# A change to a kernel

A Trainium2 kernel in Tile. Each change is traced through the code before it is run; then its result is given, and at the end why.

## The inputs

From the reference program:

~~~python
D_MODEL = 1024
BATCH = 1
SEQ = 256
DEPTH = 2
DEC_BATCH = 8
DEC_SEQ = 1
PAST_LEN = 256
PAGE_SIZE = 128
HEAD_DIM = 64
MIX_WIDTH = D_MODEL
A_HEADS = (MIX_WIDTH // 2) // HEAD_DIM
A_WIDTH = A_HEADS * HEAD_DIM
B_WIDTH = MIX_WIDTH - A_WIDTH
B_GROUPS = 4
B_GROUP_DIM = B_WIDTH // B_GROUPS
CHUNK = 128
MOBA_BLOCK = 256
MOBA_TOPK = 3
ROPE_THETA = 500000.0
ROPE_DIMS = HEAD_DIM // 4
C_HEADS = (MIX_WIDTH // 2) // HEAD_DIM
C_WIDTH = C_HEADS * HEAD_DIM
D_WIDTH = MIX_WIDTH - C_WIDTH
POOL_WINDOWS = (2, 4, 8, 16)
POOL_GROUPS = len(POOL_WINDOWS)
POOL_GROUP_DIM = D_WIDTH // POOL_GROUPS
POOL_STATE = max(POOL_WINDOWS) - 1
Q_BLOCK = 128
D_FF = ((8 * D_MODEL // 3 + 255) // 256) * 256
CONV_W = 3
EPS = 1e-6
kernel_name = "moba_gmlp_stickbreaking_pool_convffn_step"
~~~

The reference program's inputs, by name, type and shape:

~~~text
x_prompt: float32 [1, 256, 1024]
x_sample: float32 [8, 1, 1024]
cache_l0_kv: float32 [20, 128, 2, 8, 64]
cache_l1_kv: float32 [20, 128, 2, 8, 64]
page_table: int32 [8, 2]
state_l1_pool: float32 [8, 15, 512]
state_ffn_conv: float32 [2, 8, 2, 2816]
l0_norm: float32 [1024]
l0_w_in: float32 [1024, 2560]
l0_sgu_gain: float32 [512]
l0_sgu_w: float32 [4, 128, 128]
l0_sgu_b: float32 [4, 128]
l0_w_out: float32 [1024, 1024]
l1_norm: float32 [1024]
l1_w_in: float32 [1024, 2048]
l1_pool_w: float32 [4, 128, 128]
l1_pool_scale: float32 [512]
l1_w_out: float32 [1024, 1024]
ffn_norm: float32 [2, 1024]
ffn_w_gate: float32 [2, 1024, 2816]
ffn_w_up: float32 [2, 1024, 2816]
ffn_conv_w: float32 [2, 3, 2816]
ffn_conv_b: float32 [2, 2816]
ffn_w_down: float32 [2, 2816, 1024]
final_norm: float32 [1024]
~~~

## The kernel

This version passes the check below. Parts that the changes do not touch are left out, as marked.

~~~python
from contextlib import ExitStack
import numpy as np
import concourse.bass as bass
import concourse.tile as tile
from concourse import mybir
from concourse._compat import with_exitstack
F32 = mybir.dt.float32
F32R = mybir.dt.float32r
BF16 = mybir.dt.bfloat16
I32 = mybir.dt.int32
AF = mybir.ActivationFunctionType
ALU = mybir.AluOpType
AX = mybir.AxisListType
PSUM = bass.MemoryType.PSUM
P = 128
D = 1024
KD = D // P
SEQ = 256
NS = 8
T = SEQ + NS
HD = 64
NH = 8
PAST = 256
PAGE = 128
NPG = PAST // PAGE
NPHYS = 20
DFF = 2816
NF = DFF // P
EPS = 1e-6
MMB = 4
KQ = 5
WARM = 18
TW = 272
TF = 80
TG = ((0, TF), (TF, T))
YD = ((0, 0, 4), (0, 4, 8), (1, 0, 2), (1, 2, 4), (1, 6, 8), (1, 4, 6))
NEG = -1e30
SCALE = HD ** -0.5
POOLW = (2, 4, 8, 16)
NST = 15
def _split_order(ms, ks, group):
    half = len(ks) // 2
    out = []
    head, rest = ms[:group], ms[group:]
    for part in (ks[:half], ks[half:]):
        for m in head:
            out += [(m, k) for k in part]
    for m in rest:
        out += [(m, k) for k in ks]
    return out
OPEN = (KD - 2) * NF + 14
# ... lines 52 to 72 left out
_PHASES = _phases()
_NB = sum(len(o) for _, o in _PHASES)
AHEAD = _NB - KD * NF + OPEN
C8 = 6
_CHUNKS = [8] * C8 + [16] * ((_NB - 8 * C8) // 16)
assert sum(_CHUNKS) == _NB
_COLS = {"in0": {"q": 0, "k": 4, "v": 8, "bu": 12, "bv": 16}, "in1": {"q": 0, "k": 4, "v": 8, "u": 12}}
def _pack_weights(w_in0, w_out0, w_in1, w_out1, gate, up, down):
    def blocks(w):
        kt, mt = w.shape[0] // P, w.shape[1] // P
        return w.reshape(kt, P, mt, P).transpose(2, 0, 1, 3).reshape(mt * kt, P, P), kt
# ... lines 84 to 108 left out
_FIRST = [((0, 2), (0, 1)), ((2, 4), (1, 1)), ((4, 8), (1, 2)), ((8, 12), (2, 3)), ((12, 16), (3, 4)), ((0, 0), (4, 5)), ((0, 0), (5, 8))]
def _first_cols(i):
    (b, e), (m, n) = _FIRST[i]
    return (KD if i == 0 else 0), (e - b) * P, (n - m) * T
def _pack_first(gain, x, chunks):
    w = np.concatenate([c.reshape(P, -1) for c in chunks[:2]], 1)
    rows = []
    for i, ((b, e), (m, n)) in enumerate(_FIRST):
        rows.append(np.concatenate(([gain] if i == 0 else []) + [w[:, b * P:e * P], x[:, m:n].reshape(P, -1)], 1).reshape(-1))
    return np.concatenate(rows)
_VEC = {}
def _vec_layout():
    o = 0
    for n, w in (("n1", 8), ("f0", 8), ("f1", 8), ("fin", 8), ("sg", 4), ("ps", 4),
                 ("cw", 2 * 3 * NF), ("cb", 2 * NF), ("w00", 4), ("b00", 4)):
        _VEC[n] = (o, w)
        o += w
    return o
_NVEC = _vec_layout()
_CST = {}
def _consts():
    f = np.float32
    parts = []
    def add(name, a):
        full = np.zeros((P, a.shape[1]), f)
        full[: a.shape[0]] = a
        _CST[name] = (sum(x.shape[1] for x in parts), a.shape[1])
        parts.append(full)
# ... lines 137 to 141 left out
    C, S = np.ones((P, T), f), np.zeros((P, T), f)
# ... lines 143 to 147 left out
    _EDGE = np.zeros((P, 384), f)
    _EDGE[r[1:], r[1:]], _EDGE[r, 2 * P + r] = 1, 1
    _ROPE = np.ascontiguousarray(np.concatenate([C, S], 1))
# ... lines 151 to 157 left out
    add("icnt", np.concatenate([np.tile((f(1) / np.minimum(np.arange(16) + 1, w).astype(f))[None, :], (P, 1)) for w in POOLW], 1))
    return np.ascontiguousarray(np.concatenate(parts, 1))
_CST_ARR = _consts()
_INS = [
# ... lines 162 to 166 left out
_OUTS = [
# ... lines 168 to 172 left out
def tile_decoder_step(ctx: ExitStack, tc: tile.TileContext, a):
# ... lines 174 to 178 left out
        def keep(i):
            return tc.keep_in_program_order(i) if fixed[0] else i
        def matmul(self, *x, **k):
            return self.keep(nc.tensor.matmul(*x, **k))
        def transpose(self, *x, **k):
            return self.keep(nc.tensor.transpose(*x, **k))
    pe = TensorE()
    con = ctx.enter_context(tc.tile_pool(name="con", bufs=1))
    rawp = ctx.enter_context(tc.tile_pool(name="rawp", bufs=3))
    wsp = ctx.enter_context(tc.tile_pool(name="wsp", bufs=4))
    up = ctx.enter_context(tc.tile_pool(name="up", bufs=24))
    pp = ctx.enter_context(tc.tile_pool(name="pp", bufs=6))
    sm = ctx.enter_context(tc.tile_pool(name="sm", bufs=3))
    psm = ctx.enter_context(tc.tile_pool(name="psm", bufs=MMB, space=PSUM))
    psa = ctx.enter_context(tc.tile_pool(name="psa", bufs=8 - MMB, space=PSUM))
    def f4(name, shape=(P, 4, T), dt=F32):
        return up.tile(list(shape), dt, tag="u", name=name)
    def mv(name):
        return [f4(f"{name}_{x}", (P, 4, TW), F32R) for x in "hl"]
    def hl(tiles, k):
        return tiles[k // 4][0][:, k % 4, :T], tiles[k // 4][1][:, k % 4, :T]
    def at(name):
        return psa.tile([P, 512], F32, tag="at", name=name)
    X = con.tile([P, KD, T], F32, name="X")
    VEC = con.tile([P, _NVEC], F32, name="VEC")
    CST = con.tile([P, _CST_ARR.shape[1]], F32, name="CST")
    PT = con.tile([1, NS * NPG], I32, name="PT")
    con.tile([P, 24], F32, name="room")
    CSTATE = con.tile([P, 2, 2, NF, NS], F32, name="CSTATE")
    C0 = con.tile([P, 2, NF, NS], F32, name="C0")
    PALL = con.tile([P, 4, NS, 16], F32, name="PALL")
    def mmb(name):
        return psm.tile([P, 512], F32, tag="mm", name=name)
    def vec(n):
        o, w = _VEC[n]
        return VEC[:, o:o + w]
    def cst(n):
        o, w = _CST[n]
        return CST[:, o:o + w]
# ... lines 218 to 224 left out
    NT = _NB // 8
    raws, splits = {}, {}
    issued = [None]
    def late(dst, src):
        issued[0] = tc.keep_in_program_order(nc.sync.dma_start(dst, src))
    def behind(i, j):
        tc.add_manual_dep(i.ins, j.ins.name, mybir.DependencyInfo(mybir.DependencyClass.NoSync, mybir.DependencyReason.DATA), reason="order")
    def wtiles(tt):
        return [wsp.tile([P, 8 * P], F32R, tag=f"w{x}", name=f"w{x}{tt}") for x in "hl"]
    def raw(ci):
        if ci not in raws:
            n = _CHUNKS[ci] * P
            r = f4(f"raw{ci}", (P, n)) if ci < C8 else rawp.tile([P, n], F32, tag="raw", name=f"raw{ci}")
            o = (coff[ci] - 16) * P * P
            raws[ci] = r
            src = a["w"][o:o + P * n].rearrange("(p f) -> p f", p=P)
            for e in range(0, n, n // 2 if ci == 2 else n):
                d = slice(e, e + (n // 2 if ci == 2 else n))
                late(r[:, d], src[:, d])
        return raws[ci]
    LOOK, ahead = 3, {}
    pos = [0]
    def split(t):
        for tt in range(len(splits), min(t + (2 if t == 3 else LOOK), NT - 1) + 1):
            ci = chunk_of[tt]
            for c in range(ci, min(ci + 3, len(_CHUNKS))):
                raw(c)
            o = (tt * 8 - coff[ci]) * P
            src = raws[ci][:, o:o + 8 * P]
            h, l = splits[tt] = wtiles(tt)
            for i, j in zip((s.activation(h, src, AF.Copy), v.tensor_tensor(l, src, h.bitcast(F32), ALU.subtract)), ahead.pop(tt, ())):
                behind(i, j)
        return splits[t]
    spare = (32, 40)
    four = []
    inner = {}
    opened = {}
    def within(i, j):
        for f in inner.pop((i, j), ()):
            f()
    def run(order, rhs, evac, hooks=None):
        hooks = sorted((hooks or {}).items())
        n = 0
        seen, left, ps = {}, {}, {}
        for m, k in order:
            left[m] = left.get(m, 0) + 1
        for m, k in order:
            i = pos[0]
            pos[0] += 1
            h, l = split(i // 8)
            c = (i % 8) * P
            if m not in ps:
                ps[m] = opened[m] = at(f"mm{i}") if i in spare else psm.tile([P, 512], F32, tag="mm", name=f"mm{i}")
                first = True
            else:
                first = False
            left[m] -= 1
            o = ps[m][:, :T]
            xh, xl = rhs(m, k)
            free = i >= AHEAD and m == ("o", KD - 1)
            pe.matmul(o, h[:, c:c + P], xh, start=first, stop=False, skip_group_check=free)
            if i < 4 * KD:
                four.append((o, h[:, c:c + P], l[:, c:c + P], xh, xl, m if left[m] == 0 else None))
                if len(four) == 4:
                    if i == 3:
                        turns = ((2, 0), (2, 1), (4, 0), (4, 1), (4, 2), (4, 3), (2, 2), (2, 3))
                    else:
                        turns = [(x, f) for x in ((4, 2) if i // 4 in (KQ - 1, KQ + 1, KQ + 2) else (2, 4)) for f in range(4)]
                    for j, (x, f) in enumerate(turns):
                        b, wh, wl, xh, xl, d = four[f]
                        pe.matmul(b, wl if x == 2 else wh, xh if x == 2 else xl, start=False, stop=d is not None and j > 3)
                    for b, _, _, _, _, d in four:
                        if d is not None:
                            evac(d, b)
                    four.clear()
            else:
                within(i, 0)
                pe.matmul(o, h[:, c:c + P], xl, start=False, stop=False, skip_group_check=free)
                within(i, 1)
                pe.matmul(o, l[:, c:c + P], xh, start=False, stop=left[m] == 0, skip_group_check=free)
                if left[m] == 0:
                    evac(m, o)
            n += 1
            while hooks and n >= round(8 * (hooks[0][0] + 1)):
                for f in hooks.pop(0)[1]:
                    f()
    orders = dict(_PHASES)
    regs = []
    def page_regs(n):
        i = len(regs)
        loads, vals = nc.values_load_multi_w_load_instructions(PT[0:1, i:i + n], [mybir.EngineType.SP], min_val=0, max_val=NPHYS - 1)
        for x in loads:
            behind(x, issued[0])
        regs.extend(vals)
    CS = f4("ropecs", (P, 2, T))
    first, o = [], 0
    for i in range(len(_FIRST)):
        g_, w_, x_ = _first_cols(i)
        n = g_ + w_ + x_
        r = f4(f"xw{i}", (P, n))
        tc.keep_in_program_order((s if i == 1 else nc.sync).dma_start(r, a["xw"][o:o + P * n].rearrange("(p f) -> p f", p=P)))
        o += P * n
        first.append((r[:, :g_], r[:, g_:g_ + w_], r[:, g_ + w_:].rearrange("p (m t) -> p m t", t=T)))
        if i == 5:
            raw(2)
    tc.keep_in_program_order(s.dma_start(PT, a["pt"]))
    for c in (3, 4, 5):
        raw(c)
    page_regs(2)
    late(CS, a["rope"].rearrange("p (c t) -> p c t", c=2))
    page_regs(2)
    raw(6)
    page_regs(2)
    late(CST, a["cst"])
    page_regs(2)
    raw(7)
    page_regs(2)
    late(VEC, a["vec"])
    page_regs(6)
    GAIN = first[0][0]
    xin = [x[:, i, :] for _, _, x in first for i in range(x.shape[1])]
    tc.keep_in_program_order(s.preload_act_table_set("natural_log_exp_and_others"))
    warm = nc.const_aps.tensor(1.0, [P, 256], BF16)
    pw = at("warm")
    for i in range(WARM):
        tc.keep_in_program_order(pe.matmul(pw[:, :256], warm[:, :P], warm, start=i == 0, stop=i == WARM - 1))
    ident = cst("ident")
    ones = con.tile([P, P], F32, name="ones")
    v.memset(ones, 1.0)
    onesr = con.tile([P, P], F32R, name="onesr")
    g.tensor_copy(onesr, ones)
    epst = con.tile([P, 1], F32, name="epst")
    v.memset(epst, EPS)
    def operand_tile(dst, m, src, gain, pin=False):
        h, l = dst[0][:, m % 4, :T], dst[1][:, m % 4, :T]
        i = s.activation(h, src, AF.Copy, scale=gain)
        j = v.scalar_tensor_tensor(l, src, gain, h.bitcast(F32), ALU.mult, ALU.subtract)
        if pin:
            tc.keep_in_program_order(i)
            tc.keep_in_program_order(j)
    class Norm:
        def __init__(self, name, two=False):
            self.name, self.two, self.last = name, two, []
            self.acc = None
            self.seeded = False
        def seed(self, x):
            self.acc, self.seeded = x, True
        def add(self, m, src=None):
            q = sm.tile([P, T], F32, tag="sq", name=f"sq_{self.name}{m}")
            i = s.activation(q, X[:, m, :] if src is None else src, AF.Square)
            if src is not None:
                tc.keep_in_program_order(i)
            if m == KD - 1 and self.two:
                self.last.append(q)
            elif self.acc is None:
                self.acc = q
            elif m == (0 if self.seeded else 1):
                n = sm.tile([P, T], F32, tag="acc", name=f"acc_{self.name}", bufs=2)
                g.tensor_tensor(n, self.acc, q, ALU.add)
                self.acc = n
            else:
                g.tensor_tensor(self.acc, self.acc, q, ALU.add)
        def finish(self, pin=False, cut=False, inv=False):
            if not cut:
                return rstd_of([self.acc] + self.last, 1.0 / D, self.name, pin, eps=not self.seeded)
            return rstd_of(cut_sum(self.acc, self.name), 1.0 / D, self.name, pin, w=onesr, inv=inv)
    cast = [None]
    def cut_sum(x, name, pin=False):
        if name in ("f0", "n1", "f1"):
            h, l = [pp.tile([P, 384], F32R, tag="p", name=f"acc{c}_{name}")[:, o:o + T] for c, o in (("h", 24), ("l", 16))]
        else:
            h, l = [sm.tile([P, T], F32R, tag="rz", name=f"acc{c}_{name}", bufs=4) for c in "hl"]
        cast[0] = s.activation(h, x, AF.Copy)
        if pin:
            tc.keep_in_program_order(cast[0])
        g.tensor_tensor(l, x, h.bitcast(F32), ALU.subtract)
        return [h, l]
    def rstd_of(parts, scale, name, pin=False, bank=None, w=None, inv=False, eps=True):
        p = (bank or at)(f"ns_{name}")
        for i, x in enumerate(parts):
            mm = pe.matmul(p[:, :T], ones if w is None else w, x, start=i == 0, stop=i == len(parts) - 1)
            if pin:
                tc.keep_in_program_order(mm)
        R = sm.tile([P, T], F32, tag="R", name=f"R_{name}", bufs=2)
        if inv:
            L = sm.tile([P, T], F32, tag="rinv", name=f"L_{name}", bufs=1)
            s.activation(L, p[:, :T], AF.Ln, bias=epst, scale=scale)
            s.activation(R, L, AF.Exp, scale=-0.5)
            last[0] = s.activation(L, L, AF.Exp, scale=0.5)
            return R, L
        return rstd_from(p, scale, name, eps, R)
    def rstd_from(p, scale, name, eps=True, R=None):
        if R is None:
            R = sm.tile([P, T], F32, tag="R", name=f"R_{name}", bufs=2)
        s.activation(R, p[:, :T], AF.Ln, bias=epst if eps else 0.0, scale=scale)
        last[0] = s.activation(R, R, AF.Exp, scale=-0.5)
        return R
    last = [None]
    def halves(h, l, src, pin=False):
        i = s.activation(h, src, AF.Copy)
        if pin:
            tc.keep_in_program_order(i)
        v.tensor_tensor(l, src, h.bitcast(F32), ALU.subtract)
    def page_list(cache, name):
        tiles, todo = [], []
        def load(i):
            if i % NPG == 0:
                tiles.append(f4(f"{name}_{i}", (P, NPG, 512)))
            late(tiles[i // NPG][:, i % NPG, :], cache[bass.ds(regs[i], 1), :, :].rearrange("o p f -> (o p) f"))
        return tiles, [lambda i=i: load(i) for i in range(NS * NPG)]
    def drip_of(todo, n):
        def f():
            for _ in range(min(n, len(todo))):
                todo.pop(0)()
        return f
    def sample_z(name):
        qz = f4(f"qz_{name}", (P, 4, NS, 32))
        g.memset(qz, 0.0)
        return qz
    def sample_q(qz, q4, copy):
        flat = qz.rearrange("p t s c -> p t (s c)")
        for c in range(2):
            b = 64 * c
            copy(flat[b:b + 64, :, c::34], q4[b:b + 64, :, SEQ:T])
        return qz
    def sample_score(ps, qz, kt, seqs):
        for sq in seqs:
            for t in range(4):
                pe.matmul(ps[32 * t:32 * t + 32, :PAST].rearrange("p (g k) -> p g k", g=NPG), qz[:, t, sq, :],
                          kt[sq][:, :, t * P:(t + 1) * P], start=sq == 0, stop=sq == NS - 1, skip_group_check=True)
    def to_pz(src, fn):
        for pg in range(NPG):
            x = src[:, pg * P:(pg + 1) * P].rearrange("p (t x) -> p t x", x=32)[:, :, :2 * NS].rearrange("p t (s c) -> p t s c", c=2)
            for gr in range(2):
                s.activation(PZ[:, pg, 4 * gr:4 * gr + 4, NH * gr:NH * gr + NH].rearrange("p s (t c) -> p t s c", c=2), x[:, :, 4 * gr:4 * gr + 4], fn)
    def sample_av(st, pz, vtiles, name):
        pv = at(f"pv_{name}")
        for gr in range(2):
            for pg in range(NPG):
                for j in range(4):
                    sq = 4 * gr + j
                    pe.matmul(pv[32 * j:32 * j + 32, :], pz[:, pg, sq, :], vtiles[sq][:, pg, :],
                              start=gr + pg == 0, stop=gr + pg == NPG, skip_group_check=True)
        s.activation(st["msk"], pv, AF.Copy)
    def sample_out(msk, name):
        out = []
        ps = [at(f"po_{name}{r}") for r in range(2)]
        for t in range(4):
            for r, po in enumerate(ps):
                o, a0 = (HF - 2) * t, r * HF
                pe.transpose(po[:, o:o + HF], msk[a0:a0 + HF, t * P:(t + 1) * P], ident[a0:a0 + HF, a0:a0 + HF])
        for r, po in enumerate(ps):
            for c in range(2):
                out.append((64 * c, r, po[64 * c:64 * c + 64, c:c + 4 * HF:NH].rearrange("p (t s g) -> p t s g", t=4, s=2)[:, :, :, 0:2]))
        return out
    def of_half(x, r):
        return x.rearrange("p t (g r s) -> p t r s g", g=2, r=2)[:, :, r]
    PZ = con.tile([P, NPG, NS, 32], F32, name="PZ")
    g.memset(PZ, 0.0)
    qz0 = sample_z("l0")
    HF = P // 2
    def turn(blocks, name, bank=None):
        ps = [(bank or at)(f"{name}_{r}") for r in range(2)]
        for i, x in enumerate(blocks):
            for r, p in enumerate(ps):
                a0 = r * HF
                pe.transpose(p[:, i * HF:(i + 1) * HF], x[a0:a0 + HF, :], ident[a0:a0 + HF, a0:a0 + HF])
        return ps
    def v_turn(vt, src, ts, name, bank=None, e=None):
        n = len(ts)
        ps = turn([src[:, t, kb * P:(kb + 1) * P] for kb in range(2) for t in ts], f"vtp_{name}{ts[0]}", bank)
        for r, p in enumerate(ps):
            d, x = vt.rearrange("p b (t r d) -> p b t r d", r=2, d=HF)[:, :, ts[0]:ts[0] + n, r, :], p[:, :2 * n * HF].rearrange("p (b t d) -> p b t d", b=2, t=n)
            v.tensor_copy(d, x) if (e[r] if isinstance(e, tuple) else e) is v else s.activation(d, x, AF.Copy)
    def p_turn(dst, ws, name, pin=False, e=None, after=None):
        ps = turn([w[:, i * P:(i + 1) * P] for w in ws for i in range(3)], name)
        for r, p in enumerate(ps):
            d, x = dst.rearrange("p h (i r d) -> p (h i) r d", r=2, d=HF)[:, :, r, :], p[:, :6 * HF].rearrange("p (x d) -> p x d", d=HF)
            i = v.tensor_copy(d, x) if e is v else s.activation(d, x, AF.Copy)
            if pin:
                tc.keep_in_program_order(i)
            if after is not None:
                behind(i, after)
    def av(pav, vt, w, h):
        o = pav[64 * (h % 2):64 * (h % 2) + 64, :SEQ]
        pe.matmul(o, vt[:, 0, h * HD:(h + 1) * HD], w[:, :SEQ], start=True, stop=False)
        pe.matmul(o[:, P:], vt[:, 1, h * HD:(h + 1) * HD], w[:, SEQ:], start=False, stop=True)
    def gelu_set():
        tc.keep_in_program_order(s.preload_act_table_set("gelu_apprx_tanh_and_others"))
    def sigmoid_set():
        tc.keep_in_program_order(s.preload_act_table_set("sigmoid_and_others"))
    def lnexp():
        tc.keep_in_program_order(s.preload_act_table_set("natural_log_exp_and_others"))
    class Hooks(dict):
        def at(self, n, f, *args):
            self.setdefault(n, []).append(lambda: f(*args))
    def conv_prep(l):
        cw = vec("cw")
        w = lambda i: cw[:, (l * 3 + i) * NF:(l * 3 + i + 1) * NF].unsqueeze(2).to_broadcast([P, NF, NS])
        t = sm.tile([P, NF, NS], F32, tag="cprep", name=f"cprep{l}", bufs=1)
        g.tensor_tensor(C0[:, l], CSTATE[:, l, 0], w(0), ALU.mult)
        g.tensor_tensor(t, CSTATE[:, l, 1], w(1), ALU.mult)
        g.tensor_tensor(C0[:, l], C0[:, l], t, ALU.add)
        nc.sync.dma_start(a[f"cs{l}"], CSTATE[:, l, 1])
    def ffn(l, xg, R, down_evac, hooks=None):
        cw, cb = vec("cw"), vec("cb")
        wc = lambda i, j: cw[:, (l * 3 + i) * NF + j:(l * 3 + i) * NF + j + 1]
        cvo = sm.tile([P, NF, 10], F32, tag="cvo", name=f"cvo{l}", bufs=1)
        act = [mv(f"a{l}_{i}") for i in range((NF + 3) // 4)]
        half = {}
        def evac(m, o):
            n, j = m
            if n == "g":
                wk = f4(f"wk{l}_{j}", (P, 2, T))
                C = wk[:, 0, :]
                G = wk[:, 1, :]
                i = v.tensor_tensor(G, o, R, ALU.mult)
                if j < 1:
                    tc.keep_in_program_order(i)
                s.activation(C, G, AF.Identity, scale=wc(2, j), bias=cb[:, l * NF + j:l * NF + j + 1])
                v.scalar_tensor_tensor(C[:, 1:SEQ], G[:, 0:SEQ - 1], wc(1, j), C[:, 1:SEQ], ALU.mult, ALU.add)
                v.scalar_tensor_tensor(C[:, 2:SEQ], G[:, 0:SEQ - 2], wc(0, j), C[:, 2:SEQ], ALU.mult, ALU.add)
                v.tensor_tensor(C[:, SEQ:T], C[:, SEQ:T], C0[:, l, j, :], ALU.add)
                s.activation(cvo[:, j, :], G[:, SEQ - 2:T], AF.Copy)
                s.activation(C, C, AF.Gelu_apprx_tanh)
                half[j] = wk
            else:
                wk = half.pop(j)
                C, A = wk[:, 0, :], wk[:, 1, :]
                v.tensor_tensor(A, o, C, ALU.mult)
                halves(*hl(act, j), A)
                if j >= NF - 2:
                    halves(*hl(act, j + 2), A)
        run(orders[f"ff{l}"], lambda m, k: hl(xg, k), evac)
        nc.sync.dma_start(a[f"cv{l}"], cvo)
        lnexp()
        run(orders[f"dn{l}"], lambda m, k: hl(act, k), down_evac, hooks)
    def residual(gain, name, operand=True, R=None, plain=False):
        xg = [mv(f"xg_{name}{i}") for i in range(2)] if operand else None
        nrm = Norm(name, not operand)
        def evac(m, o):
            m = m[1]
            if R is not None and not plain:
                z = sm.tile([P, T], F32, tag="rz", name=f"z_{name}{m}", bufs=4)
                v.tensor_tensor(z, o, R, ALU.mult)
                o = z
            if plain and m == KD - 1:
                end(o)
                return
            v.tensor_tensor(X[:, m, :], X[:, m, :], o, ALU.add)
            if operand:
                operand_tile(xg[m // 4], m, X[:, m, :], gain[:, m:m + 1])
            nrm.add(m)
            if not operand:
                s.activation(X[:, m, :], X[:, m, :], AF.Copy, scale=gain[:, m:m + 1])
        return xg, nrm, evac
    def pick(xg):
        return lambda m, k: hl(xg, k)
    def sub(ph, names):
        return [(m, k) for m, k in orders[ph] if m[0] in names]
    xg = [mv(f"xg_0{i}") for i in range(2)]
    nrm = Norm("n0")
    sqw = [f4(f"sqw{i}") for i in range(2)]
    def square(m):
        tc.keep_in_program_order(s.activation(sqw[m // 4][:, m % 4, :], xin[m], AF.Square))
    for tt in range(2):
        splits[tt] = wtiles(tt)
    def part(i, eng):
        (b, e), _ = _FIRST[i]
        h, l = [w[:, (b % 8) * P:(b % 8) * P + (e - b) * P] for w in splits[b // 8]]
        src = first[i][1]
        tc.keep_in_program_order(s.activation(h, src, AF.Copy) if eng is s else v.tensor_copy(h, src))
        return lambda: tc.keep_in_program_order(v.tensor_tensor(l, src, h.bitcast(F32), ALU.subtract))
    def whole(tt, cut=(0, 8)):
        if tt not in splits:
            splits[tt] = wtiles(tt)
        c = slice(cut[0] * P, cut[1] * P)
        h, l = [x[:, c] for x in splits[tt]]
        ci = chunk_of[tt]
        o = (tt * 8 - coff[ci]) * P
        src = raws[ci][:, o + c.start:o + c.stop]
        tc.keep_in_program_order(s.activation(h, src, AF.Copy))
        tc.keep_in_program_order(v.tensor_tensor(l, src, h.bitcast(F32), ALU.subtract))
    def operand(m):
        operand_tile(xg[m // 4], m, xin[m], GAIN[:, m:m + 1], pin=True)
    part(0, v)()
    operand(0)
    part(1, s)()
    for m in range(1, 4):
        part(m + 1, v if m == 3 else s)()
        operand(m)
        for i in ((), (0,), (1, 2), ())[m]:
            square(i)
    operand(4)
    whole(2, (0, 4))
    square(3)
    operand(5)
    whole(2, (4, 8))
    operand(6)
    operand(7)
    whole(3)
    whole(4)
    for m in range(4, KD):
        square(m)
    add = lambda o, x, y: tc.keep_in_program_order(v.tensor_tensor(o, x, y, ALU.add))
    add(sqw[0], sqw[0], sqw[1])
    add(sqw[0][:, 0:2, :], sqw[0][:, 0:2, :], sqw[0][:, 2:4, :])
    add(sqw[0][:, 0, :], sqw[0][:, 0, :], sqw[0][:, 1, :])
    x0 = cut_sum(sqw[0][:, 0, :], "n0", pin=True)
    whole(5)
    whole(6)
    rope = f4("rope")
    R0, held = [], []
    def norm0():
        p = at("ns_n0")
        def one(i):
            tc.keep_in_program_order(pe.matmul(p[:, :T], onesr, x0[i], start=i == 0, stop=i == 1))
        blk(38, one, 0)
        blk(39, one, 1)
        blk(39, lambda: root0(p))
    def root0(p):
        R = rstd_from(p, 1.0 / D, "n0")
        R0.append(R)
        for m, o in held:
            tc.keep_in_program_order(in0_evac(m, o))
        for i in range(2):
            tc.keep_in_program_order(v.tensor_tensor(rope[:, i, :], CS[:, i, :], R, ALU.mult))
    maskb0 = con.tile([P, 384], BF16, name="maskb0")
    g.memset(maskb0[:, P:SEQ], 0.0)
    def masks():
        for b in (0, SEQ):
            tc.keep_in_program_order(s.activation(maskb0[:, b:b + P], cst("m0"), AF.Copy))
    q4, k4, v4 = f4("q4"), f4("k4"), f4("v4")
    bv4, bu4 = f4("bv4"), f4("bu4")
    shuf = [(i ^ 8) if i < 16 else i for i in range(32)]
    def in0_evac(m, o):
        n, t = m
        if not R0:
            held.append((m, o))
            return
        if n in "qk":
            d = (q4 if n == "q" else k4)[:, t, :]
            z = sm.tile([P, T], F32, tag="rz", name=f"rz_{n}{t}", bufs=4)
            v.stream_shuffle(z, o, shuf)
            if n == "q":
                v.scalar_tensor_tensor(d, o, SCALE, rope[:, 0, :], ALU.mult, ALU.mult)
            else:
                v.tensor_tensor(d, o, rope[:, 0, :], ALU.mult)
            if n == "q":
                v.scalar_tensor_tensor(z, z, SCALE, rope[:, 1, :], ALU.mult, ALU.mult)
            else:
                v.tensor_tensor(z, z, rope[:, 1, :], ALU.mult)
            v.tensor_tensor(d, d, z, ALU.add)
        else:
            return v.tensor_tensor({"v": v4, "bv": bv4, "bu": bu4}[n][:, t, :], o, R0[0], ALU.mult)
    ktiles, kload = page_list(a["kt0"], "K0")
    vtiles, vload = page_list(a["vp0"], "V0")
    st0 = {}
    vt = f4("vt0", (P, 2, 512))
    catA, catB = mv("catA0"), mv("catB0")
    def heads(t):
        return [(q4[b:b + 64, t, :], k4[b:b + 64, t, :]) for b in (0, 64)]
    def s_qk(t):
        pss, hd = [at(f"S0_{2 * t + i}") for i in range(2)], heads(t)
        for ps, (qh, kh) in zip(pss, hd):
            tc.keep_in_program_order(pe.matmul(ps[:, 0:P], qh[:, 0:P], kh[:, 0:P], start=True, stop=False, skip_group_check=True))
        for ps, (qh, kh) in zip(pss, hd):
            tc.keep_in_program_order(pe.matmul(ps[:, P:384], qh[:, P:SEQ], kh[:, 0:SEQ], start=False, stop=True, skip_group_check=True))
        for i, ps in enumerate(pss):
            s_soft(2 * t + i, ps)
    def s_soft(h, ps):
        st = sm.tile([P, 4], F32, tag="st", name=f"st0_{h}")
        pr = pp.tile([P, 384], F32, tag="p", name=f"p0_{h}")
        for i, c in enumerate((slice(0, P), slice(P, 384))):
            v.tensor_tensor_reduce(out=pr[:, c], in0=ps[:, c], in1=maskb0[:, c], scale=-1.0, scalar=-NEG, op0=ALU.add, op1=ALU.min, accum_out=st[:, i:i + 1])
        for i, c in enumerate((slice(0, P), slice(P, 384))):
            e = s.activation(pr[:, c], pr[:, c], AF.Exp, bias=st[:, i:i + 1], scale=-1.0, accum_out=st[:, 2 + i:3 + i])
            st0["exp", h, i] = e
        i = v.reciprocal(st[:, 2:4], st[:, 2:4])
        if h > 5:
            behind(i, st0["sum"])
        v.tensor_scalar(pr[:, 0:P], pr[:, 0:P], st[:, 2:3], None, ALU.mult)
        s.activation(pr[:, P:384], pr[:, P:384], AF.Copy, scale=st[:, 3:4])
        st0["p", h] = pr
    def s_tr(t):
        pT = st0["pT", t] = f4(f"pT0_{t}", (P, 2, 384))
        p_turn(pT, [st0.pop(("p", 2 * t + i)) for i in range(2)], f"pt0_{t}", e=v if t > 1 else s, after=cast[0] if t == 1 else None)
    def s_av(t):
        w = st0.pop(("pT", t))
        pav = at(f"pav0_{t}")
        for hh in range(2):
            av(pav, vt, w[:, hh, :], 2 * t + hh)
        halves(catA[0][:, t, :SEQ], catA[1][:, t, :SEQ], pav[:, :SEQ])
    L1 = PAST + 1
    def sm_soft():
        own = sm.tile([P, 4, 32], F32, tag="own", name="own", bufs=1)
        g.memset(own, 0.0)
        for c in range(2):
            b = 64 * c
            v.tensor_tensor(own[b:b + 64, :, c:2 * NS:2], q4[b:b + 64, :, SEQ:T], k4[b:b + 64, :, SEQ:T], ALU.mult)
        pS = st0["sc"]
        for t in range(4):
            pe.matmul(pS[32 * t:32 * t + 32, PAST:L1], own[:, t, :], ones[:, 0:1], start=True, stop=True, skip_group_check=True)
        st = sm.tile([P, 2], F32, tag="sts", name="sts", bufs=1)
        v.tensor_reduce(st[:, 0:1], pS[:, :L1], AX.X, ALU.max, negate=True)
        pr = pp.tile([P, L1], F32, tag="p", name="psamp")
        s.activation(pr, pS[:, :L1], AF.Exp, bias=st[:, 0:1], accum_out=st[:, 1:2])
        v.reciprocal(st[:, 1:2], st[:, 1:2])
        v.tensor_scalar(pr, pr, st[:, 1:2], None, ALU.mult)
        ow = sm.tile([P, 4 * NS], F32, tag="ow", name="ow", bufs=1)
        v.tensor_scalar(ow, cst("sm"), pr[:, PAST:L1], None, ALU.mult)
        st0["ps"], st0["ow"] = pr, ow
    def sm_tr():
        pr = st0["ps"]
        pP = mmb("pP")
        for pg in range(NPG):
            pe.transpose(pP[:, pg * P:(pg + 1) * P], pr[:, pg * P:(pg + 1) * P], ident)
        to_pz(pP, AF.Copy)
        pO = mmb("pO")
        pe.matmul(pO[:, :4 * NS], cst("hs"), st0["ow"], start=True, stop=True)
        ob = sm.tile([P, 4, NS], F32, tag="ob", name="ob", bufs=1)
        s.activation(ob, pO[:, :4 * NS].rearrange("p (t s) -> p t s", s=NS), AF.Copy)
        st0["ob"] = ob
        st0["msk"] = f4("msk0", (P, 512))
    def sm_out():
        osam = sm.tile([P, 4, NS], F32, tag="osam", name="osam", bufs=1)
        v.tensor_tensor(osam, st0["ob"], v4[:, :, SEQ:T], ALU.mult)
        for b, r, po in sample_out(st0["msk"], "l0"):
            o = of_half(osam[b:b + 64], r)
            v.tensor_tensor(o, o, po, ALU.add)
        halves(catA[0][:, :, SEQ:T], catA[1][:, :, SEQ:T], osam)
    sguc = f4("sguc", (P, 2, 4, P))
    def sgu_load():
        late(sguc[:, 0], a["sguw"].rearrange("p (g t) -> p g t", t=P))
        late(sguc[:, 1], a["sgub"].rearrange("p (g t) -> p g t", t=P))
    def sgu_mask():
        tril = sm.tile([P, P], F32, tag="tril", name="tril", bufs=1)
        tc.keep_in_program_order(v.tensor_scalar(tril, cst("m0"), 0.0, None, ALU.is_lt))
        v.tensor_tensor(tril, tril, ident, ALU.add)
        g.tensor_tensor(sguc[:, 0], sguc[:, 0], tril.unsqueeze(1).to_broadcast([P, 4, P]), ALU.mult)
    def sum4(e, t4, name):
        acc = sm.tile([P, T], F32, tag="acc", name=name, bufs=2)
        tc.keep_in_program_order(e.tensor_tensor(acc, t4[:, 0, :], t4[:, 1, :], ALU.add))
        e.tensor_tensor(acc, acc, t4[:, 2, :], ALU.add)
        st0["sum"] = e.tensor_tensor(acc, acc, t4[:, 3, :], ALU.add)
        return acc
    SUM1, SUM2 = v, v
    def gm_first():
        gelu_set()
        tc.keep_in_program_order(s.activation(bv4, bv4, AF.Gelu_apprx_tanh))
        lnexp()
    def gm_mean():
        st0["acc"] = cut_sum(sum4(SUM1, bv4, "bsum"), "bsum")
    def gm_var():
        pmu = mmb("pmu")
        for i, x in enumerate(st0["acc"]):
            pe.matmul(pmu[:, :T], onesr, x, start=i == 0, stop=i == 1)
        mu = sm.tile([P, T], F32, tag="sq", name="mu")
        i = s.activation(mu, pmu[:, :T], AF.Copy, scale=1.0 / 512)
        behind(st0["exp", 5, 0], i)
        behind(st0["exp", 5, 1], i)
        ahead[18] = i, v.tensor_tensor(bv4, bv4, mu.unsqueeze(1).to_broadcast([P, 4, T]), ALU.subtract)
        sq4 = f4("sq4")
        s.activation(sq4, bv4, AF.Square)
        st0["acc"] = cut_sum(sum4(SUM2, sq4, "bsq"), "bsq")
    def gm_norm():
        Rb = rstd_of(st0["acc"], 1.0 / 512, "sgu", bank=mmb, w=onesr)
        for t in range(4):
            v.scalar_tensor_tensor(bv4[:, t, :], bv4[:, t, :], vec("sg")[:, t:t + 1], Rb, ALU.mult, ALU.mult)
        bvn = sm.tile([P, 4, NS], F32, tag="bvn", name="bvn", bufs=1)
        g.tensor_copy(bvn, bv4[:, :, SEQ:T])
        nc.sync.dma_start(a["bvn"], bvn)
        st0["vgt"] = f4("vgt", (P, 2, 512))
    def gm_tr():
        v_turn(st0["vgt"], bv4, range(4), "sgu", mmb, v)
    def gm_own():
        wide = lambda n: vec(n).unsqueeze(2).to_broadcast([P, 4, NS])
        bs = bv4[:, :, SEQ:T]
        g.tensor_tensor(bs, bs, wide("w00"), ALU.mult)
        g.tensor_tensor(bs, bs, wide("b00"), ALU.add)
    def gm_gate(t):
        pf = mmb(f"pf{t}")
        for c in range(2):
            pe.matmul(pf[:, c * P:(c + 1) * P], st0["vgt"][:, c, t * P:(t + 1) * P], sguc[:, 0, t, :], start=True, stop=True)
        v.tensor_tensor(bv4[:, t, :SEQ].rearrange("p (c t) -> p c t", c=2), pf[:, :SEQ].rearrange("p (c t) -> p c t", c=2),
                        sguc[:, 1, t, :].unsqueeze(1).to_broadcast([P, 2, P]), ALU.add)
        v.tensor_tensor(bu4[:, t, :], bu4[:, t, :], bv4[:, t, :], ALU.mult)
        halves(catB[0][:, t, :T], catB[1][:, t, :T], bu4[:, t, :])
    def gm_gelu():
        i = s.preload_act_table_set("gelu_apprx_tanh_and_others")
        tc.keep_in_program_order(i)
        behind(i, last[0])
        tc.keep_in_program_order(s.activation(bu4, bu4, AF.Gelu_apprx_tanh))
    hk = Hooks()
    fixed[0] = True
    blk = lambda b, f, *x: hk.at(b / 8 - 1, f, *x)
    def sm_q():
        st0["qz"] = sample_q(qz0, q4, lambda o, i: s.activation(o, i, AF.Copy))
    def sm_score():
        st0["sc"] = at("sc0")
        sample_score(st0["sc"], st0["qz"], ktiles, range(NS))
    def late_x(m):
        late(X[:, m:m + 2, :], a["x"].rearrange("p (m t) -> p m t", t=T)[:, m:m + 2, :])
# ... lines 828 to 848 left out
    blk(141, gm_gelu)
    blk(143, lambda: nc.sync.dma_start(a["k0"], k4))
    blk(144, gm_tr)
    blk(144, s_tr, 2)
    blk(144, s_tr, 3)
    blk(152, gm_own)
    for t in range(4):
        blk(152, gm_gate, t)
    blk(159, lambda: sample_av(st0, PZ, vtiles, "l0"))
    run(orders["in0"], pick(xg), in0_evac, hk)
    nc.sync.dma_start(a["v0"], v4)
    hk = Hooks()
    blk(4, sm_out)
    blk(4, lambda: v_turn(vt, v4, range(4), "v0", e=(s, v)))
    for t in range(4):
        blk(9, s_av, t)
# ... lines 865 to 871 left out
    R = nrm.finish(cut=True)
# ... lines 873 to 887 left out
    plp = sm.tile([P, 4, NST], F32, tag="plp", name="plp", bufs=1)
# ... lines 889 to 892 left out
    def norm1():
        x = cut_sum(nrm1.acc, "n1")
        p = at("ns_n1")
        R1.append(None)
        def one(i):
            pe.matmul(p[:, :T], onesr, x[i], start=i == 0, stop=i == 1)
        def last_one():
            nonlocal R
            one(1)
            R = rstd_from(p, 1.0 / D, "n1")
            sigmoid_set()
            R1[0] = R
            for m, o in early:
                in1_evac(m, o)
        inner[(pos[0], 0)] = [lambda: one(0)]
        inner[(pos[0] + 2, 1)] = [last_one]
    R1 = []
    edge = f4("edge", (P, 384))
    late(edge, a["edge"])
    keeps = [con.tile([P, 385], F32, name=f"keep{i}") for i in range(2)]
# ... lines 913 to 915 left out
    def stick(w, z, t):
        n, keep = 384, keeps[t % 2]
        for a0, a1 in ((1, P), (P + 1, n)):
            s.activation(keep[:, a0:a1], z[:, a0:a1], AF.Sigmoid, scale=-1.0)
        s.activation(w, z, AF.Sigmoid)
        v.tensor_tensor_scan(keep[:, 1:n][:, ::-1], keep[:, 1:n][:, ::-1], edge[:, 1:][:, ::-1], 0.0, ALU.mult, ALU.max)
        v.tensor_tensor(w, w, keep[:, 1:], ALU.mult)
    def stick_all(w, z):
        n = PAST
        keep = pp.tile([P, n], F32, tag="p", name="keep_s")
        s.activation(keep, z, AF.Sigmoid, scale=-1.0)
        s.activation(w, z, AF.Sigmoid)
        v.tensor_tensor_scan(keep[:, ::-1], keep[:, ::-1], edge[:, P:P + 1].to_broadcast([P, n]), 1.0, ALU.mult, ALU.max)
        v.tensor_tensor(w[:, :n - 1], w[:, :n - 1], keep[:, 1:], ALU.mult)
    def z_qk(t):
        pss = [at(f"Z1_{2 * t + i}") for i in range(2)]
        hd = [(q4[b:b + 64, t, :], k4[b:b + 64, t, :]) for b in (0, 64)]
        for ps, (qh, kh) in zip(pss, hd):
            pe.matmul(ps[:, 0:P], qh[:, 0:P], kh[:, 0:P], start=True, stop=False, skip_group_check=True)
        for ps, (qh, kh) in zip(pss, hd):
            pe.matmul(ps[:, P:384], qh[:, P:SEQ], kh[:, 0:SEQ], start=False, stop=True, skip_group_check=True)
        for i, ps in enumerate(pss):
            w = st1["w", 2 * t + i] = pp.tile([P, 384], F32, tag="p", name=f"w1_{2 * t + i}")
            stick(w, ps[:, :384], 2 * t + i)
        if t == 3:
            lnexp()
    def z_tr(t, pin=False):
        pT = st1["pT", t] = f4(f"pT1_{t}", (P, 2, 384))
        p_turn(pT, [st1.pop(("w", 2 * t + hh)) for hh in range(2)], f"pt1_{t}", pin)
    def z_av(t):
        pav, pT = at(f"pav1_{t}"), st1.pop(("pT", t))
        for hh in range(2):
            av(pav, vt, pT[:, hh, :], 2 * t + hh)
        halves(catA[0][:, t, :SEQ], catA[1][:, t, :SEQ], pav[:, :SEQ])
    def zs_q():
        st1["qz"] = sample_q(qz1, q4, v.tensor_copy)
    def zs_score():
        ps = at("sc1")
        sample_score(ps, st1["qz"], ktiles, range(NS))
        w = st1["zs"] = pp.tile([P, PAST], F32, tag="p", name="zs")
        stick_all(w, ps[:, :PAST])
    def zs_tr():
        pP = mmb("pP1")
        for pg in range(NPG):
            pe.transpose(pP[:, pg * P:(pg + 1) * P], st1["zs"][:, pg * P:(pg + 1) * P], ident)
        to_pz(pP, AF.Copy)
        st1["msk"] = f4("msk1", (P, 512))
    def zs_out():
        osam = sm.tile([P, 4, NS], F32, tag="osam", name="osam1", bufs=1)
        for b, r, po in sample_out(st1["msk"], "l1"):
            v.tensor_copy(of_half(osam[b:b + 64], r), po)
        halves(catA[0][:, :, SEQ:T], catA[1][:, :, SEQ:T], osam, True)
    PW = 16
    U, A, B = [f4(f"pool{x}", (P, 4, PW + SEQ)) for x in "uab"]
# ... lines 970 to 972 left out
    def pool_in(t, o):
        v.tensor_tensor(U[:, t, PW:], o[:, :SEQ], R[:, :SEQ], ALU.mult)
        v.tensor_tensor(PALL[:, t, :, NST], o[:, SEQ:T], R[:, SEQ:T], ALU.mult)
    def pool_sum():
        g.tensor_copy(plp, U[:, :, PW + SEQ - NST:])
        src = U
        for t, W in enumerate(POOLW):
            d = A if t % 2 == 0 else B
            v.tensor_tensor(d[:, t:, PW:], src[:, t:, PW:], src[:, t:, PW - W // 2:PW + SEQ - W // 2], ALU.add)
            src = d
            v.scalar_tensor_tensor(pl[:, t, :SEQ], src[:, t, PW:], 1.0 / W, U[:, t, PW:], ALU.mult, ALU.subtract)
            hd = sm.tile([P, 16], F32, tag="hd", name=f"hd{t}", bufs=2)
            v.tensor_tensor(hd[:, :W], src[:, t, PW:PW + W], icnt[:, t, :W], ALU.mult)
            v.tensor_tensor(pl[:, t, :W], hd[:, :W], U[:, t, PW:PW + W], ALU.subtract)
            ss = sm.tile([P, NS], F32, tag="ss", name=f"ss{t}", bufs=2)
            v.tensor_reduce(ss, PALL[:, t, :, 16 - W:16], AX.X, ALU.add)
            v.scalar_tensor_tensor(pl[:, t, SEQ:T], ss, 1.0 / W, PALL[:, t, :, NST], ALU.mult, ALU.subtract)
    def pool_cut():
        st1["pw"] = f4("pwr", (P, 2, 4, P), F32R)
        st1["pl"] = mv("plr")
        for src, h, l in ((pw, st1["pw"][:, 0], st1["pw"][:, 1]), (pl, *(i[:, :, :T] for i in st1["pl"]))):
            s.activation(h, src, AF.Copy)
            v.tensor_tensor(l, src, h.bitcast(F32), ALU.subtract)
    def pool_mix(t):
        pm = mmb(f"pm{t}")
        w = [st1["pw"][:, i, t, :] for i in range(2)]
        x = [i[:, t, :T] for i in st1["pl"]]
        for i, j in ((0, 0), (0, 1), (1, 0)):
            pe.matmul(pm[:, :T], w[i], x[j], start=i + j == 0, stop=i == 1)
        hh, ll = catB[0][:, t, :T], catB[1][:, t, :T]
        gs = vec("ps")[:, t:t + 1]
        s.activation(hh, pm[:, :T], AF.Copy, scale=gs)
        v.scalar_tensor_tensor(ll, pm[:, :T], gs, hh.bitcast(F32), ALU.mult, ALU.subtract)
    def in1_evac(m, o):
        n, t = m
        if R1 == [None]:
            early.append((m, o))
            return
        if n == "q":
            v.scalar_tensor_tensor(q4[:, t, :], o, SCALE, R, ALU.mult, ALU.mult)
        elif n == "u":
            pool_in(t, o)
        else:
            v.tensor_tensor((k4 if n == "k" else v4)[:, t, :], o, R, ALU.mult)
    hk = Hooks()
    fixed[0] = True
    blk = lambda b, f, *x: hk.at(b / 8 - 1, f, *x)
    blk(19, norm1)
    blk(33, pool_sum)
# ... lines 1022 to 1028 left out
    blk(93, z_tr, 0)
    blk(105, z_tr, 1, True)
    blk(105, z_qk, 2)
    blk(105, lambda: sample_av(st1, PZ, vtiles, "l1"))
    blk(117, z_qk, 3)
    blk(117, z_tr, 2)
# ... lines 1035 to 1038 left out
    for i, b in enumerate((109, 111, 113, 115)):
        blk(b, pool_mix, i)
    blk(117, lambda: v_turn(vt, v4, range(0, 2), "v1", mmb))
    run(orders["in1"], pick(xg), in1_evac, hk)
    hk = Hooks()
    blk(6, z_tr, 3, True)
    blk(6, lambda: v_turn(vt, v4, range(2, 4), "v1", mmb))
    blk(6, zs_out)
    for t in range(4):
# ... lines 1048 to 1052 left out
    R, RI = nrm.finish(cut=True, inv=True)
    gelu_set()
    _, nrm, evac = residual(vec("fin"), "fin", operand=False, R=R, plain=True)
    def over_r(m):
        if m == 0:
            E = sm.tile([P, T], F32, tag="rz", name="eps_r", bufs=4)
            s.activation(E, RI, AF.Square, scale=(EPS * D / P) ** 0.5)
            nrm.seed(E)
        tc.keep_in_program_order(v.tensor_tensor(X[:, m, :], X[:, m, :], RI, ALU.mult))
    def add_x():
        o = opened["o", KD - 1][:, :T]
        tc.keep_in_program_order(v.tensor_tensor(o, o, X[:, KD - 1, :], ALU.add))
# ... lines 1065 to 1068 left out
    HV = [slice(*c) for c in TG]
    fin4 = f4("fin4", (P, 2, T))
    keep = tc.keep_in_program_order
    def end(o):
        for c in HV:
            keep(s.activation(fin4[:, 0, c], o[:, c], AF.Square))
        keep(v.tensor_scalar(X[:, KD - 1, :], o, vec("fin")[:, KD - 1:KD], None, ALU.mult))
    ffn(1, xg, R, evac, hk)
    ns = [at(f"ns_end{i}") for i in range(2)]
    for i, c in enumerate(HV):
        keep(pe.matmul(ns[i][:, c], ones, nrm.acc[:, c], start=True, stop=False))
    for i, c in enumerate(HV):
        keep(pe.matmul(ns[i][:, c], ones, fin4[:, 0, c], start=False, stop=True))
    r = fin4[:, 1, :]
    for i, c in enumerate(HV):
# ... lines 1084 to 1088 left out
    Y = []
# ... lines 1090 to 1098 left out
def _lay(inp):
    f = {n: np.asarray(x) for n, x in inp.items()}
    x = np.concatenate([f["x_prompt"].reshape(SEQ, D), f["x_sample"].reshape(NS, D)])
    col = lambda w: w.reshape(-1, P).T
    kt = lambda c: c[:, :, 0].reshape(NPHYS, P, 4, P).transpose(0, 3, 2, 1).reshape(NPHYS, P, 512)
    vecs = {"n1": col(f["l1_norm"]), "f0": col(f["ffn_norm"][0]), "f1": col(f["ffn_norm"][1]),
            "fin": col(f["final_norm"]), "sg": col(f["l0_sgu_gain"]), "ps": col(f["l1_pool_scale"]),
            "cw": col(f["ffn_conv_w"].reshape(-1)), "cb": col(f["ffn_conv_b"].reshape(-1)),
            "w00": np.tile(f["l0_sgu_w"][:, 0, 0][None, :], (P, 1)), "b00": np.tile(f["l0_sgu_b"][:, 0][None, :], (P, 1))}
    ws = _pack_weights(f["l0_w_in"], f["l0_w_out"], f["l1_w_in"], f["l1_w_out"], f["ffn_w_gate"], f["ffn_w_up"], f["ffn_w_down"])
    xt = x.T.reshape(KD, P, T).transpose(1, 0, 2)
    return {
# ... lines 1111 to 1123 left out
        "sgub": np.tile(f["l0_sgu_b"].reshape(1, 512), (P, 1)),
        "poolw": f["l1_pool_w"].transpose(1, 0, 2).reshape(P, 512),
    }
def kernel(**inputs):
# ... lines 1128 to 1132 left out
    for n, arr in lay.items():
        arr = np.ascontiguousarray(arr)
        arrays["in_" + n] = arr
        aps[n] = nc.dram_tensor("in_" + n, arr.shape, mybir.dt.from_np(arr.dtype), kind="ExternalInput").ap()
    for n, shape in _OUTS:
        aps[n] = nc.dram_tensor("out_" + n, shape, F32, kind="ExternalOutput").ap()
    with tile.TileContext(nc, schedule_with_timeline_sim=True) as tc:
        tile_decoder_step(tc, aps)
    r = _run(nc, [arrays], core_ids=[0])
# ... lines 1142 to 1144 left out
    def kv(k, w):
        st = np.stack([o[k].transpose(2, 1, 0).reshape(T, NH, HD), o[w].transpose(2, 1, 0).reshape(T, NH, HD)], 1)
        return st[None, :SEQ], st[SEQ:, None]
# ... lines 1148 to 1161 left out
~~~

## The check

Each version is built for the chip and then run in the instruction-level simulator with its race detector on. The run must end, and the outputs must be finite and agree with the reference within bounds. A version can fail by a data race, a semaphore race, a deadlock, NaN or inf, wrong values, a read of memory that it has not written, or a refusal by the build. The simulator fills memory that was never written with NaN and refuses most reads of bytes that still belong to an earlier tile. Tile gives a tile its slot at its first write; tiles of one tag take their slots in the order in which the code first writes them, while other ready work may be reordered; a deadlock over slots is found when the kernel is built. The race detector takes semaphore waits and drains, with what follows from them, as order. Queue order serves between TensorE's matmuls and transposes, except in the row-tile case below; on another engine it does not order a compute instruction's write after an earlier compute instruction's read, whatever the distance. It also counts as data races, when nothing orders them, two engines on one PSUM bank and 32-partition quadrant, reads included; two matmuls from different row tiles of one tiling mode into one bank and quadrant; and two Pool instructions in which different Q7 cores both read or both write the same 16 partitions, the cores being counted from each operand's start partition. A wait on an engine's compute instruction covers its earlier compute instructions. Most reads of SBUF or PSUM bytes last written under another tensor's name are refused, padding included.

## Change 1, to the kernel above

~~~diff
--- before.py
+++ after.py
@@ -397,6 +397,7 @@
         cast[0] = s.activation(h, x, AF.Copy)
         if pin:
             tc.keep_in_program_order(cast[0])
+            return [h, l], lambda: tc.keep_in_program_order(v.tensor_tensor(l, x, h.bitcast(F32), ALU.subtract))
         g.tensor_tensor(l, x, h.bitcast(F32), ALU.subtract)
         return [h, l]
     def rstd_of(parts, scale, name, pin=False, bank=None, w=None, inv=False, eps=True):
@@ -630,8 +631,9 @@
     add(sqw[0], sqw[0], sqw[1])
     add(sqw[0][:, 0:2, :], sqw[0][:, 0:2, :], sqw[0][:, 2:4, :])
     add(sqw[0][:, 0, :], sqw[0][:, 0, :], sqw[0][:, 1, :])
-    x0 = cut_sum(sqw[0][:, 0, :], "n0", pin=True)
+    x0, low0 = cut_sum(sqw[0][:, 0, :], "n0", pin=True)
     whole(5)
+    low0()
     whole(6)
     rope = f4("rope")
     R0, held = [], []
@@ -645,10 +647,12 @@
     def root0(p):
         R = rstd_from(p, 1.0 / D, "n0")
         R0.append(R)
-        for m, o in held:
+        for m, o in held[:4]:
             tc.keep_in_program_order(in0_evac(m, o))
         for i in range(2):
             tc.keep_in_program_order(v.tensor_tensor(rope[:, i, :], CS[:, i, :], R, ALU.mult))
+        for m, o in held[4:]:
+            in0_evac(m, o)
     maskb0 = con.tile([P, 384], BF16, name="maskb0")
     g.memset(maskb0[:, P:SEQ], 0.0)
     def masks():
~~~

### Trace

1. The hunks in diff order.
 - `cut_sum`: with `pin` true it now returns `[h, l]` plus a lambda that issues `v.tensor_tensor(l, x, h.bitcast(F32), ALU.subtract)`, pinned. The Pool subtract is skipped on that path. Tiles: `h`, `l` of tag `rz` (bufs=4).
 - Call site: `x0, low0 = ...`, with `low0()` issued between `whole(5)` and `whole(6)`.
 - `root0`: `held[:4]` is evacuated pinned, then `rope` is written, then `held[4:]` is evacuated unpinned.

2. Does another caller receive the tuple by mistake? The printed callers are `cut_sum(self.acc, self.name)` in `finish`, `cut_sum(sum4(...), "bsum")`, the `"bsq"` one and `cut_sum(nrm1.acc, "n1")`. None passes `pin`; `finish` hands its own `pin` only to `rstd_of`. Those four still get a list. The n0 caller unpacks two values and `x0` is again `[h, l]`, so `x0[i]` in `one` works.

3. Who writes `x0[1]` before the matmul reads it? `low0()` runs at trace time, before `run(orders["in0"], ...)` fires `blk(39, one, 1)`. The write is therefore recorded before the read, under the same tile name, over all [P, T]. Tile derives a Vector-to-TensorE wait from it. The lambda closes over `l`, `x`, `h`, which are locals of that one call, so late binding changes nothing.

4. Legality of the new Vector operation: output F32R [128, 264] in SBUF; inputs F32 `sqw[0][:, 0, :]` and `h` bitcast to F32, all from partition 0. `halves` issues the same form. The two SBUF inputs start in the same quadrant, so the hang described in the Trainium skill's VectorE page, which needs inputs in different quadrants, cannot arise.

5. Is `x` still intact at the delayed read? The last writer of `sqw[0][:, 0, :]` is the third `add`. `whole(5)` writes only `splits[5]`, and nothing printed writes `sqw` afterwards. Its `u` slot can be released only after `low0`, because the release depends on all accessors. The `h` cast is a ScalarE read of the add's output, and `low0` reads `h` across engines, which gets a semaphore.

6. Slots of `rz`: first writes are `acch_n0`, then `accl_n0` after `whole(5)`. `whole` writes only `wh`/`wl`, so no other `rz` tile is first written between them. The order within the tag is unchanged, and the next `rz` tiles are the `z` tiles of `in0_evac`.

7. Could the Vector position create a cycle? Tags `wh`/`wl` have 4 slots. Split 4 takes the slot of split 0, split 5 that of split 1, split 6 that of split 2. So `whole(5)` waits for the matmuls of blocks 8..15, and `low0` stands behind it. The norm matmuls are issued after 38 and 39 blocks. Blocks 8..15 precede them on TensorE and need only `xg`, splits 0 and 1, all written before `low0`. Chain: blocks 8..15, `l` of split 5, `low0`, then `one(1)`. Each link points backward.
 - `whole(6)` after `low0` waits for blocks 16..23, which again precede block 38.
 - Split 7 would reuse split 3, whose blocks 24..31 also precede the norm.

8. Does the longer life of `sqw[0]` starve tag `u` (24 slots)? `whole(5)` reads chunk 5, already loaded; blocks 8..15 write no `u` tile. `low0` therefore depends on no later `u` allocation, and the slot comes free without help from a tile waiting for it.

9. What is in `held` at `root0`? Hook 39 fires when n is 39, after index 38. `spare = (32, 40)` marks new outputs opened at 32 and 40, and the `four` path ends at i=31, with 4 × 8 blocks. That points to four finished outputs by block 39; the fifth ends at index 39, after the hook. `_phases` is partly left out, so the count is an inference. With four, `held[4:]` is empty and the loop matches the old one.

10. If `held` were longer? The extra outputs would be evacuated after `rope` is written, with `R0` filled. A q or k entry would then read a written `rope`; a v entry does not use it. Dropping the pin removes a fixed order in the schedule; Tile still tracks the data dependencies. `held` is not appended to during the loops because `R0` is non-empty.

11. Does moving the subtract from Pool lose an order other code relied on? `cast[0]` still names the ScalarE cast, and later `cut_sum` calls overwrite it before `s_tr(1)` uses it. No manual dependency named the Pool operation. The subtraction is the same arithmetic in fp32, so `l` keeps its value.

12. Forecast: no fault was found. The riskiest new access is the `low0` write of `accl_n0` behind `whole(5)`, read by `one(1)`; it is closed by the call order before `run` and by blocks 8..15 preceding the norm on TensorE. Residual risk lies in the unprinted `_phases` and callers. A pass is expected.

Verdict before the run: it passes the check (chance of passing: 92 in 100).

### Result

The version passed the check. It also gave the right result on a Trainium2 chip.

## Why change 1 passed

A near version read memory that it had not written, or went out of bounds:

~~~text
RuntimeError: Attempt to read data for sbuf tensor rope_372 (id: 54) accessed memory that's uninitialized
~~~

From that version to this one:

~~~diff
--- before.py
+++ after.py
@@ -643,15 +643,15 @@
             tc.keep_in_program_order(pe.matmul(p[:, :T], onesr, x0[i], start=i == 0, stop=i == 1))
         blk(38, one, 0)
-        blk(40, one, 1)
-        blk(40, lambda: root0(p))
+        blk(39, one, 1)
+        blk(39, lambda: root0(p))
     def root0(p):
         R = rstd_from(p, 1.0 / D, "n0")
         R0.append(R)
-        for m, o in held:
-            i = in0_evac(m, o)
-            if i is not None:
-                tc.keep_in_program_order(i)
+        for m, o in held[:4]:
+            tc.keep_in_program_order(in0_evac(m, o))
         for i in range(2):
             tc.keep_in_program_order(v.tensor_tensor(rope[:, i, :], CS[:, i, :], R, ALU.mult))
+        for m, o in held[4:]:
+            in0_evac(m, o)
     maskb0 = con.tile([P, 384], BF16, name="maskb0")
     g.memset(maskb0[:, P:SEQ], 0.0)
~~~

The place most easily broken is the order in `root0`: evacuations of q or k read `rope`, and `rope` is written there.

`blk(39, ...)` fires once n reaches 39, after index 38. The fifth output likely covers indices 32 to 39 (`spare = (32, 40)`). It is then absent from `held`. When it finishes, `R0` is filled and the pinned writes of `rope` have been issued. The four outputs held come from the first 32 blocks; each must return an instruction to be pinned, as only the branch for v, bv and bu does. That branch uses `R0[0]`, not `rope`. So `held[4:]` is likely empty.

In the near version `blk(40, ...)` fires after index 39. `evac` precedes `n += 1`, so a fifth entry was already held, and one loop over all of `held` ran before `rope` was written. Its `in0_evac` reached `rope[:, 0, :]`, hence the message about `rope_372` being uninitialized. Its `if i is not None` fits an entry of q or k, which returns nothing. The new split would also put such an entry after the writes (not run with 40).

The rule comes from the code and the message: a read issued ahead of its tile's first write finds memory that this tile has not written.

The trace in hindsight. Steps 9 and 10 decided it: hook 39 fires before the fifth evacuation, and a later entry "would then read a written `rope`". Step 9 rested on the left-out `_phases`; the near version's message names only `rope`, but together with the pass it supports the count and points to the fifth entry as the reader of `rope`. Step 11's order of `cast[0]` rests on left-out hook lines. The result settles the doubts about slots and about the moved subtract for the check, and the chip run gave the right result. Step 12 named `low0` as the riskiest access, whereas the near fault lay in the order around `rope`, treated only in steps 9 and 10.

To carry over. When a hook that flushes held outputs moves by one block, or its loop is reordered, count which outputs are held at that trip and check that each tile their evacuation reads is written before it.
